# A change to a kernel

A Trainium2 kernel in raw Bass. Each change is traced through the code before it is run; then its result is given, and at the end why.

## The inputs

From the reference program:

~~~python
D_MODEL = 1024
BATCH = 1
SEQ = 256
DEPTH = 2
GRID_W = 64
CTX_LEN = 256
N_EVEN = (DEPTH + 1) // 2
N_ODD = DEPTH // 2
HEAD_DIM = 64
ATTN_HEADS = 8
KV_HEADS = 2
GQA_GROUP = ATTN_HEADS // KV_HEADS
WINDOW = 128
ATTN_BLOCK = 128
ROPE_BASE = 10000.0
GMLP_GROUPS = 8
GMLP_DIM = 64
CHUNK = 128
Q_W = ATTN_HEADS * HEAD_DIM
KV_W = KV_HEADS * HEAD_DIM
A_W = GMLP_GROUPS * GMLP_DIM
IN_W = Q_W + 2 * KV_W + 2 * A_W
MIX_W = Q_W + A_W
POOL_WINDOWS = (2, 4, 8, 16)
POOL_GROUPS = 4
POOL_DIM = D_MODEL // POOL_GROUPS
PEER_HEADS = 8
PEER_NKEYS = 128
PEER_EXPERTS = PEER_NKEYS * PEER_NKEYS
PEER_TOPK = 16
PEER_DKEY = 256
PEER_DHALF = PEER_DKEY // 2
PEER_BLOCK = 128
N_MOD = 6
EPS = 1e-6
DEPTH_2 = 1
NSA_HEADS = 8
NSA_KV_GROUPS = 2
NSA_HEADS_PER_GROUP = NSA_HEADS // NSA_KV_GROUPS
NSA_HEAD_DIM = 64
CMP_BLOCK = 32
CMP_STRIDE = 16
CMP_RATIO = CMP_BLOCK // CMP_STRIDE
CMP_HIDDEN = 256
SLC_BLOCK = 64
SLC_TOPK = 16
WINDOW_2 = 512
Q_BLOCK = 128
GLA_HEADS = 4
GLA_KEY_DIM = 64
def setup_inputs(seed=0):
    out = dict(first_inputs(seed))
    for name, value in second_inputs(seed + 1).items():
        if name != "x":
            out[name + "_2"] = value
    return out
def setup_inputs(seed=0):
    import zlib
    import numpy as np
    out = dict(_drawn_inputs(seed))
    spreads = {}
    factors = {'attn_sink': 8.0,
     'gmlp_b_s': 3.473,
     'pool_scale': 3.291,
     'cmp_pos_k_2': 64.0,
     'cmp_b1_k_2': 64.0,
     'cmp_b2_k_2': 64.0,
     'cmp_pos_v_2': 31.231,
     'cmp_b1_v_2': 28.04,
     'cmp_b2_v_2': 28.212,
     'gla_norm_g_2': 7.335,
     'b_grp_2': 28.96,
     'b_exp_2': 14.339,
     'g_final_2': 8.439,
     'cmp_w1_k_2': 3.696,
     'cmp_w2_k_2': 3.507,
     'g_ffn_2': 4.641}
    for name, (base, spread) in spreads.items():
        noise = np.random.default_rng([zlib.crc32(name.encode()), seed]).standard_normal(out[name].shape)
        drawn = base * np.exp(spread * noise) if base else spread * noise
        out[name] = __import__('jax').numpy.asarray(drawn.astype(out[name].dtype))
    for name, factor in factors.items():
        out[name] = (out[name] * factor).astype(out[name].dtype)
    return out
~~~

## The kernel

This version passes the check below. Parts that the changes do not touch are left out, as marked.

~~~python
from contextlib import ExitStack
import concourse.bass as bass
import numpy as np
from concourse import mybir
F32 = mybir.dt.float32
U32 = mybir.dt.uint32
I32 = mybir.dt.int32
ALU = mybir.AluOpType
ACT = mybir.ActivationFunctionType
AX = mybir.AxisListType.X
P = 128
T = 256
NT = T // P
D = 1024
KT = D // P
# ... lines 16 to 20 left out
PICKS = 128
# ... lines 22 to 37 left out
COL_AT, COL_W = offsets([
# ... lines 39 to 43 left out
NORMS = ["n1_0", "nctx", "n2_0", "n1_1", "n2_1", "nf1", "nmix", "nffn", "nf2"]
TURNS = ["t1_0", "tctx", "tcat", "t2_0", "t2_1", "tmix", "tzy", "tffn"]
# ... lines 46 to 66 left out
def query_no(l, s):
    return 9 * l + s + 2
def normed(tag, n):
    return NORM_ORDER.index((tag, n - 1)) + 1
def turned(tag, n):
    return 4 * TURNS.index(tag) + n
# ... lines 73 to 80 stand in the diff
QUARTERS.update({3 + 13 * i // 10: [(3 + i // 4, i % 4)] for i in range(20)})
QUERIED = {j: parts[-1][0] for j, parts in QUARTERS.items() if parts[-1][1] == 3}
def selections(l, m, head=1):
    return 9 * l + (m + 1 if m else head) + 1
PER = 2
GROUPS = PICKS * NT // PER
# ... lines 87 to 91 left out
def slot_free(l, n):
    return GROUPS * l + users(place_of(n), n)[-1] // PER + 1
# ... lines 94 to 145 left out
def program(nc, a, out):
    ctx = ExitStack()
    with ctx:
# ... lines 149 to 154 left out
        S = Sems()
        const = sb("const", [P, CONST_W])
        cols = sb("cols", [P, COL_W])
# ... lines 158 to 162 left out
        hT = sb("hT", [P, KT, T])
# ... lines 164 to 167 left out
        bank = [ctx.enter_context(nc.psum_tensor(f"bank{i}", [P, 512], F32)) for i in range(8)]
# ... lines 169 to 186 left out
        def col(name):
            at, n = COL_AT[name]
            return cols[:, at:at + n]
# ... lines 190 to 193 left out
        ones = cst("ones")
        band = cst("band").rearrange("p (k g t) -> p k g t", k=NT, g=4)
        wsT = col("wsT").rearrange("p (g q) -> p g q", g=8)
        keysT = col("keysT").rearrange("p (l s n) -> p l s n", l=2, s=2)
        wr = col("wr").rearrange("p (k n) -> p k n", k=KT)
        cv = Carve(0)
# ... lines 200 to 206 stand in the diff
        qk = m1(NT, 640)
        qT = m1(4, T)
        at_scs = m1.at
        scs = [m1(4, 512), h[:, :, :].rearrange("p a (b c) -> p (a b) c", b=2)]
        ctxn = Carve(at_scs)(NT, D)
        hcT = h[:, :, :].rearrange("p a b -> p (a b)").rearrange("p (k t) -> p k t", k=KT)
# ... lines 213 to 221 left out
        own = cst("band")
        cwin = own[:, 0:504].rearrange("p (k n) -> p k n", k=KT)
        mbias, mrows = own[:, 512:1024], own[:, 1024:1536]
        mrows1, mrows2 = rows[:, 8:520], rows[:, 556:1068]
        both = own[:, 1536:1792].rearrange("p (k n) -> p k n", k=KT)
        pat = cst("pat")
# ... lines 228 to 233 stand in the diff
        gt = arena[:, ARENA - 1024:ARENA].rearrange("p (a b) -> p a b", a=2)
        qb = pe_(4, 4, P)
        gx = qb.rearrange("p a b c -> p (a b c)")[:, 0:D].rearrange("p (a b) -> p a b", a=2)
        s16 = [pe_(16, P), gvec[:, :, :].rearrange("p a b -> p (a b)").rearrange("p (a b) -> p a b", b=P)]
        class Temps:
            def __init__(self, base):
# ... lines 240 to 257 left out
        def dealt(name, c, k=KT):
# ... lines 259 to 261 left out
        loads, slots, freed, wat = [], [], [], {}
        turn = list(range(RING))
        def enter(load, used, k=None):
            turn.append(turn.pop(0 if k is None else turn.index(k)))
            slots.append(turn[-1])
            loads.append(load)
            freed.append(used)
        def stream(tag, aps, used, places=None):
            wat[tag] = len(loads)
            for c, ap in enumerate(aps):
                enter(ap, used(c), places and places[c])
        lent = {}
        def lend(l):
            lent[l] = turn[0:2]
            for _ in range(2):
                enter(None, ("up_used", GROUPS * (l + 1)))
# ... lines 278 to 281 left out
        stream("mod0", [dealt("mod_w_0", c) for c in FIRST], lambda i: ("modp", i + 1))
        stream("in1", [dealt("attn_in_w", c) for c in range(4)],
               lambda c: (("pin1", 2), ("operands", operand("pctx", 2)), ("pin1", 6), ("pin1", 8))[c])
        def mod_row(r):
            return dealt("mod_w_0", 4 + r) if r < 8 else dealt("mod_w_1", r - 8)
        def query_used(l):
            return lambda c: ("pq", query_no(l, QUERY.index((c, 1))))
        stream("rows", [mod_row(r) for r in range(15)], lambda r: ("modp", 4 + r + 1), (0, 0, 1, 0, 1, 0, 2, 1, 0, 2, 1, 0, 3, 2, 1))
        stream("out1", [dealt("attn_out_w", c) for c in range(2)], lambda c: ("pout1", 3 + c), (0, 3))
        stream("wq0", [dealt("peer_w_q_0", 0)], query_used(0), (2,))
        stream("row_last", [mod_row(15)], lambda r: ("modp", 4 + 15 + 1), (1,))
        stream("wq0_more", [dealt("peer_w_q_0", c) for c in (1, 2)], lambda i: query_used(0)(i + 1), (1, 0))
# ... lines 294 to 306 stand in the diff
        stream("w1k", [dealt("cmp_w1_k_2", 0, 16)], lambda c: ("hid", 1))
        stream("w1v", [dealt("cmp_w1_v_2", 0, 16)], lambda c: ("hid", 1))
        stream("in2_fill", [dealt("w_in_2", c) for c in Z_ORDER[3:8]], lambda i: ("pin2", 2 * i + 8))
        stream("nsa", [dealt("w_proj_nsa_2", 0, 4)], lambda c: ("branch", 4))
        stream("in2_last", [dealt("w_in_2", c) for c in Z_ORDER[8:10]], lambda i: ("pin2", 2 * i + 18))
        stream("gla", [dealt("w_proj_gla_2", 0, 4)], lambda c: ("branch", 8))
        stream("out2", [dealt("w_out_2", c) for c in range(2)], lambda c: ("pout2", c + 3), (2, 1))
        def query_load(l, c):
            if c == 3:
                return wat[f"wq{l}_last"]
            return wat["wq0_more"] + c - 1 if l == 0 and c else wat[f"wq{l}"] + c
        def row_load(r):
            return wat["rows"] + r if r < 15 else wat["row_last"]
        def z_load(c):
            i = Z_ORDER.index(c)
            for tag, first in (("in2_last", 8), ("in2_fill", 3), ("in2_third", 2), ("in2", 0)):
                if i >= first:
                    return wat[tag] + i - first
        def slot(i):
            _, k, n = loads[i].shape
            return ring[:, slots[i], 0:k * n].rearrange("p (k n) -> p k n", k=k)
        w_landed = [S[f"w_landed{i}"] for i in range(RING)]
        def wait_weight(eng, i):
            eng.wait_ge(w_landed[slots[i]], 16 * sum(loads[j] is not None and slots[j] == slots[i] for j in range(i + 1)))
        def gslot(l, n):
            k = place_of(n)
            if k < 4:
                return G_arena[:, k]
# ... lines 335 to 361 left out
        xs = mo(KT, 2 * CAP)
# ... lines 363 to 422 left out
        def _(sp):
            def load_mod_bias():
                for c in range(4):
                    sp.dma_start(modb[32 * c:32 * c + 1], a["mod_b"][0:1, 512 * c:512 * c + 512]).then_inc(S["in_modb"], 16)
            def load_gain(i):
                if i >= 2:
                    sp.wait_ge(S["gain_used"], i - 1)
                sp.dma_start(gvec[:, i % 2, :], a["gains"][i:i + 1, :].to_broadcast([P, D])).then_inc(g_landed[i % 2], 16)
            def load_weight(i):
                earlier = [j for j in range(i) if slots[j] == slots[i]]
                if earlier:
                    sem, value = freed[earlier[-1]]
                    sp.wait_ge(S[sem], value)
                sp.dma_start(slot(i), loads[i]).then_inc(w_landed[slots[i]], 16)
            def load_weights(tag, n):
                for i in range(wat[tag], wat[tag] + n):
                    load_weight(i)
            load_weight(0)
            sp.dma_start(cols[:, 0:16], a["cols"][:, 0:16]).then_inc(S["in_c"], 16)
            sp.dma_start(const[:, 0:288], a["const"][:, 0:288]).then_inc(S["in_ident"], 16)
            sp.dma_start(x[:, :, :], a["x"].rearrange("(t p) d -> p t d", p=P)).then_inc(S["in_x"], 16)
            load_mod_bias()
            load_weight(1)
            load_gain(0)
            load_weight(2)
            load_weight(3)
            sp.dma_start(ctxn, a["ctx"].rearrange("(t p) d -> p t d", p=P)).then_inc(S["in_ctx"], 16)
            load_weight(wat["in1"])
            load_weight(wat["in1"] + 1)
            band_at = CONST_AT["band"][0]
            sp.dma_start(const[:, 288:band_at], a["const"][:, 288:band_at]).then_inc(S["in_const"], 16)
            sp.wait_ge(S["cB"], 1)
            sp.dma_start(mbias[0:8], a["mod_b"][0, 2048:6144].rearrange("(r n) -> r n", r=8)).then_inc(S["in_mbias"], 16)
            sp.dma_start(mbias[8:20], a["mod_b"][1, :].rearrange("(r n) -> r n", r=12)).then_inc(S["in_mbias"], 16)
            load_weight(wat["in1"] + 2)
            load_weight(wat["in1"] + 3)
            sp.dma_start(cols[:, 16:COL_W], a["cols"][:, 16:COL_W]).then_inc(S["in_cols"], 16)
            sp.dma_start(rows[:, 0:8], a["rows"][:, 0:8].to_broadcast([P, 8])).then_inc(S["in_rows"], 16)
            sp.dma_start(posi[:, :], a["pos3"]).then_inc(S["in_pos"], 16)
            load_gain(1)
            load_weights("rows", 15)
# ... lines 464 to 474 stand in the diff
            load_gain(4)
# ... lines 476 to 483 stand in the diff
            wait_gathered(sp, 1, PICKS * NT - 1)
            load_weights("in2", 2)
            load_weights("in2_third", 1)
            load_weights("w1k", 1)
            sp.dma_start(rows[:, 8:ROW_W], a["rows"][:, 8:ROW_W].to_broadcast([P, ROW_W - 8])).then_inc(S["in_rows"], 16)
            load_weights("w1v", 1)
            load_weights("in2_fill", 5)
            load_weights("nsa", 1)
            load_gain(7)
            load_weights("in2_last", 2)
            load_weights("gla", 1)
            load_weights("out2", 2)
            load_gain(8)
            def load_expert(i, j, k):
                w = ("w_gate_2", "w_up_2", "w_down_2")[j]
                sp.dma_start(w_moe[3 * k + j], a[w][2 * i + k]).then_inc(moe_landed[3 * k + j], 16)
            sp.wait_ge(S["branch"], 4)
            load_expert(0, 0, 1)
            sp.wait_ge(S["branch"], 8)
            load_expert(0, 0, 0)
            sp.wait_ge(S["zy"], 4)
            load_expert(0, 1, 1)
            load_expert(0, 2, 1)
            sp.wait_ge(S["pout2"], 4)
            load_expert(0, 1, 0)
            load_expert(0, 2, 0)
            for i in range(1, PAIRS):
                for j in range(3):
                    for k in range(2):
                        sp.wait_ge(S[("moe_g", "moe_u", "moe_y")[j]], 8 * i)
                        load_expert(i, j, k)
            for t in range(NT):
                sp.wait_ge(S["out_ready"], t + 1)
                sp.dma_start(out[P * t:P * t + P, :], h[:, t]).then_inc(S["stored"], 16)
            sp.wait_ge(S["stored"], 16 * NT)
        @block.gpsimd
        def _(pool):
            for l in range(2):
                for n in range(PICKS * NT):
# ... lines 523 to 525 left out
                    elif n == HEAD:
                        pool.wait_ge(S["idx_ready"], 9 * l + 2)
                    elif n % (2 * HEAD) == 0:
                        pool.wait_ge(S["idx_ready"], 9 * l + n // (2 * HEAD) + 2)
                    if users(place_of(n), n):
                        if n % PER == 0:
                            pool.wait_ge(S["up_used"], slot_free(l, n))
                    elif n == 4 and l == 0:
# ... lines 534 to 541 stand in the diff
                        S[f"gathered{place_of(n)}"], 16)
        @block.scalar
        def _(act_):
            link = Chain(act_, S["act_chain"])
            def evac(tag, dsts, banks, before=0):
                for k, (dst, src) in enumerate(zip(dsts, banks)):
# ... lines 548 to 559 left out
            def tile_sum(src, junk, t):
                act_.activation(junk[:, t], src[:, t], ACT.Square, accum_out=stat[:, t:t + 1]).then_inc(S["norm_sum"], 1)
            def tile_root(tag, t):
                act_.wait_ge(S["norm_mean"], rooted(tag, t))
                act_.activation(stat[:, 4 + t:5 + t], stat[:, 2 + t:3 + t], ACT.Sqrt).then_inc(S["norm_root"], 1)
            def root_table():
                act_.activation(stat[:, 12:13], ones[:, 0:1], ACT.Sqrt)
            def tile_turned_out(tag, t, dst=hT):
                for half in range(2):
                    g = 2 * t + half
                    act_.wait_ge(S["turned"], turned(tag, g + 1))
# ... lines 571 to 575 left out
            def mod_total_out(n):
                act_.wait_ge(S["mod"], 16 + n + 1)
                act_.activation(flat(mod)[:, 512 * n:512 * n + 512], bank[6][:, :], ACT.Copy).then_inc(S["mod_ev"], 1)
            act_.wait_ge(S["in_c"], 16)
            act_.activation(cols[:, 0:16], cols[:, 0:16], ACT.Silu).then_inc(S["silu_c"], 1)
            act_.wait_ge(S["in_ident"], 16)
            root_table()
            def first_out(i):
                act_.wait_ge(S["modp"], i + 1)
                act_.activation(mparts[:, i], bank[i % 2][:, :], ACT.Copy).then_inc(S["modp_ev"], 1)
                act_.wait_ge(S["mod"], i + 1)
                c = FIRST[i]
                act_.activation(flat(mod)[:, 512 * c:512 * c + 512], bank[2 + i % 2][:, :], ACT.Copy).then_inc(S["mod_ev"], 1)
            def context_out(i):
                act_.wait_ge(S["mod"], 4 + i + 1)
                c = FIRST[i]
                act_.activation(flat(modc)[:, 512 * c:512 * c + 512], bank[2 + i % 2][:, :], ACT.Copy).then_inc(S["mod_ev"], 1)
            def x_half_out(half):
                for t in range(NT):
                    act_.wait_ge(S["turned"], turned("t1_0", NT * half + t + 1))
# ... lines 596 to 655 left out
            for r in range(8):
                act_.wait_ge(S["mod"], 8 + r + 1)
                act_.activation(flat(mod)[:, 2048 + 512 * r:2560 + 512 * r], bank[r % 4][:, :], ACT.Copy).then_inc(S["mod_ev"], 1)
            transposes_out("tcat")
            def peer(l):
                tag = f"t2_{l}"
                def enter(t):
                    act_.wait_ge(S["x_mix"], NT * l + t + 1)
                    tile_sum(x, h, t)
                    tile_root(f"n2_{l}", t)
                def turned_out(g):
                    act_.wait_ge(S["turned"], turned(tag, g + 1))
                    act_.activation(hT[:, 4 * (g % 2):4 * (g % 2) + 4, P * (g // 2):P * (g // 2) + P],
                                    bank[g][:, :].rearrange("p (k t) -> p k t", k=4), ACT.Copy).then_inc(S["turned_ev"], 1)
                def query_out(s):
                    act_.wait_ge(S["pq"], query_no(l, s))
                    act_.activation(flat(qb[:, s % 4]), bank[4 + s % 2][:, :], ACT.Copy).then_inc(S["pq_ev"], 1)
                def head_out(hh):
                    act_.wait_ge(S["pq"], 9 * l + hh + 1)
                    act_.activation(flat(qb[:, 0])[:, 256 * hh:256 * hh + 256], bank[4 + hh][:, 0:256], ACT.Copy).then_inc(
                        S["pq_ev"], 1)
                    act_.wait_ge(S["ps"], 9 * l + hh + 1)
                    act_.activation(s16[0][:, 2 * hh:2 * hh + 2, :],
                                    bank[6][:, 256 * hh:256 * hh + 256].rearrange("p (a b) -> p a b", a=2),
                                    ACT.Copy).then_inc(S["ps_ev"], 1)
                def score_out(s):
                    c, t = QUERY[s]
                    act_.wait_ge(S["ps"], query_no(l, s))
# ... lines 684 to 687 left out
                    part = gate[:, t, 32 * c:32 * c + 32] if m else gate[:, 0, 16 * head:16 * head + 16]
                    act_.wait_ge(S["gate_in"], selections(l, m, head))
                    act_.activation(part, part, ACT.Exp).then_inc(S["gate_exp"], 1)
                enter(0)
                turned_out(0)
                turned_out(1)
                if l:
                    enter(1)
                head_out(0)
                head_out(1)
                gate_out(0, 0)
                if l == 0:
                    enter(1)
                query_out(1)
                def weigh(j):
                    t, at = PER * j // PICKS, PER * j % PICKS
                    part = act[:, t, at:at + PER]
                    act_.wait_ge(S["down_used"], GROUPS * l + j + 1)
                    link(act_.activation(part, part, ACT.Gelu_apprx_tanh))
                    if j in (0, 8) or j % HEAD == 0:
                        act_.wait_ge(S["gates"], selections(l, j // HEAD, j // 8))
                    for k in range(at, at + PER):
                        ins = act_.activation(act[:, t, k:k + 1], act[:, t, k:k + 1], ACT.Copy, scale=gate[:, t, k:k + 1])
                    link(ins)
                    if j >= 2:
                        act_.wait_ge(S["up_used"], GROUPS * l + j - 1)
# ... lines 714 to 716 left out
                for j in range(GROUPS):
# ... lines 718 to 734 left out
                    first = ("n1_1", "nf1")[l]
                    if (g, i) == (11, 0):
                        act_.wait_ge(S["x_peer"], NT * l + 1)
                        tile_sum(x, h, 0)
                    if (g, i) == (13, 0):
                        tile_root(first, 0)
                    if l and (g, i) == (14, 2):
                        act_.wait_ge(S["normed"], normed("nf1", 1))
                        tile_sum(x, h, 0)
                    if l and (g, i) == (15, 0):
                        tile_root("nmix", 0)
# ... lines 746 to 750 left out
            tile_sum(x, h, 1)
            tile_root("n1_1", 1)
# ... lines 753 to 758 left out
            tile_sum(x, h, 1)
            tile_root("nf1", 1)
            act_.wait_ge(S["normed"], normed("nf1", 2))
            tile_sum(x, h, 1)
            tile_root("nmix", 1)
# ... lines 764 to 871 left out
            for t in range(NT):
                act_.wait_ge(S["x_mix"], NT * 2 + t + 1)
                tile_sum(x, h, t)
                tile_root("nffn", t)
# ... lines 876 to 910 left out
            for t in range(NT):
                act_.wait_ge(S["x_moe"], t + 1)
                tile_sum(x, h, t)
                tile_root("nf2", t)
        @block.vector
        def _(v):
# ... lines 917 to 961 left out
            def top16(step, values, indices, scores, rows):
                for r in rows:
                    if step == 0:
                        ins = v.max(values(r)[:, 0:8], scores(r))
                    elif step == 1:
                        ins = v.max_index(indices(r)[:, 0:8], values(r)[:, 0:8], scores(r))
                    elif step == 2:
                        ins = v.match_replace(scores(r), values(r)[:, 0:8], scores(r), NEG)
                    elif step == 3:
# ... lines 971 to 988 left out
            link(v.memset(cwin, 0.0))
            link(v.memset(both, 0.0))
            v.memset(mbias, 0.0).then_inc(S["cB"], 1)
            v.wait_ge(S["silu_c"], 1)
            for k in range(2):
                v.tensor_copy(both[:, :, k:k + 1], cols[:, 8 * k:8 * k + 8].rearrange("p (a b) -> p a b", b=1)).then_inc(S["cB"], 1)
            v.tensor_copy(cwin[:, :, 31:32], cols[:, 0:8].rearrange("p (a b) -> p a b", b=1)).then_inc(S["cB"], 1)
# ... lines 996 to 1002 left out
            for half in range(2):
                v.wait_ge(S["mod_ev"], 2 * half + 2)
                scale = by_half(mod[:, 1], half)
                link(v.scalar_tensor_tensor(out=scale, in0=scale, scalar=1.0, in1=by_half(g1, half), op0=ALU.add, op1=ALU.mult))
                for t in range(NT):
# ... lines 1008 to 1010 left out
                    v.tensor_tensor(part, part, by_half(mod[:, 0], half), ALU.add).then_inc(S["normed" if half else "x1_half"], 1)
            rope = cst("rope").rearrange("p (t f) -> p t f", t=NT)
            def rope1(t, n, c0):
# ... lines 1014 to 1016 left out
                for axis in range(2):
# ... lines 1018 to 1027 left out
                    last = v.tensor_tensor(o2, o2, u2, ALU.add)
                    if axis:
                        last.then_inc(S["rope1"], 1)
                    else:
                        link(last)
# ... lines 1033 to 1123 left out
            v.wait_ge(S["modp"], 12)
            v.tensor_tensor(mrows, bank[7][:, :], mbias, ALU.add).then_inc(S["rows_made"], 1)
# ... lines 1126 to 1133 left out
            gain_into(mod[:, 4], "norm2_0").then_inc(S["gain_used"], 1)
            v.wait_ge(S["gain_used"], 2)
            def peer(l):
                def start(t):
                    v.wait_ge(S["x_mix"], NT * l + t + 1)
                    tile_mean(f"n2_{l}", t)
                    shifted(t)
                def shifted(t):
                    tile_norm(f"n2_{l}", t, x, h, mod[:, 4], mod[:, 3])
                add_tile(0, (4, 5) if l == 0 else (0, 1), mod[:, 2], ("pout1", "py_pool")[l], "x_mix")
                start(0)
                if l:
                    add_tile(1, (2, 3), mod[:, 2], "py_pool", "x_mix")
                    start(1)
                def top_k(m, step, h0=0, h1=2):
# ... lines 1149 to 1151 left out
                    if step == 0:
                        v.wait_ge(S["ps_ev"], query_no(l, QUERY.index((c, t))) if h1 == 2 else 9 * l + 1)
                    if step < 5:
                        top16(step, lambda r: v16[:, r // 2, r % 2], lambda r: i16[:, r], lambda r: s16[t][:, 4 * c + r], sides)
                    elif step == 5:
# ... lines 1157 to 1160 left out
                    elif step < 11:
                        top16(step - 6, lambda r: bv[:, r], lambda r: bp[:, r], lambda r: cand[:, r], range(h0, h1))
                    elif step == 11:
# ... lines 1164 to 1173 left out
                    elif step < 14:
# ... lines 1175 to 1193 left out
                def down(g):
                    t, hh = g // 8, g % 8
                    for k in range(HEAD):
# ... lines 1197 to 1204 left out
                        if l == 0 and (g, k) == (0, 0):
                            tile_mean("n2_0", 1)
# ... lines 1207 to 1219 left out
                        elif g < BLOCKS - 2 and n % 4 < 3 and n - n // 4 < STEPS:
                            top_k(g // 2 + 1, n - n // 4)
                        if g < BLOCKS - 2 and n == 24:
                            gates(g // 2 + 1)
                def add_experts(t):
                    v.wait_ge(S["up_used"], GROUPS * l + GROUPS // NT * (t + 1))
                    v.wait_ge(S["pq_ev"], query_no(l, 7))
                    if l:
                        v.wait_ge(S["mod_ev"], 16 + 12)
# ... lines 1229 to 1249 stand in the diff
                        tile_mean("n1_1", 0)
                    if l and g == 11:
                        tile_mean("nf1", 0)
                    if l and g == 13:
                        tile_gained("nf1", 0, x, wait_gain(v, "final_1"))
                    if l and g == 14:
                        tile_mean("nmix", 0)
                    if l == 0 and g == 14:
                        v.wait_ge(S["mod_ev"], 16 + 6)
                        gain_into(mod[:, 1], "norm1_1").then_inc(S["gain_used"], 1)
                        pool_scale = wait_gain(v, "pool")
                        v.tensor_tensor(mod[:, 2], mod[:, 2], pool_scale, ALU.mult).then_inc(S["gain_used"], 1)
                        v.wait_ge(S["gain_used"], 4)
                        tile_norm("n1_1", 0, x, h, mod[:, 1], mod[:, 0])
                if l == 0:
                    v.wait_ge(S["mod_ev"], 16 + 10)
                    gain_into(mod[:, 4], "norm2_1").then_inc(S["gain_used"], 1)
# ... lines 1267 to 1274 left out
            tile_norm("n1_1", 1, x, h, mod[:, 1], mod[:, 0])
# ... lines 1276 to 1446 left out
            last = b4[:, :, :, 63]
            for q in range(2):
                ins = v.tensor_tensor(gt2[:, q].rearrange("p (c s) -> p c s", s=64), bc(last[:, q], 2, 64), b4[:, q], ALU.subtract)
# ... lines 1450 to 1455 left out
            for i, n in enumerate(HALVES):
                b_first, b_later = halves(flat_b, n)
                first, later = halves(decays[i], n)
                border = bc(b_first[:, :, n - 1], 2, n)
                v.tensor_tensor(first, border, b_first, ALU.subtract)
# ... lines 1461 to 1473 left out
            for i, n in enumerate(HALVES):
                v.wait_ge(S["lev_exp"], i + 1)
                first, later = halves(decays[i], n)
                v.tensor_tensor(first, first, halves(flat(gkT), n)[0], ALU.mult)
# ... lines 1478 to 1571 left out
            add_out2(0, 1).then_inc(S["x_mix"], 1)
# ... lines 1573 to 1577 left out
            add_out2(1, 1).then_inc(S["x_mix"], 1)
# ... lines 1579 to 1656 left out
        def _(pe):
# ... lines 1658 to 1671 left out
            def tile_transposes(src, t):
                for half in range(2):
                    for q in range(4):
                        ins = pe.transpose(tile(bank[2 * t + half], q), tile(src[:, t], 4 * half + q), ident)
                    ins.then_inc(S["turned"], 1)
# ... lines 1677 to 1683 left out
            def project_out1(t, c):
                pe.wait_ge(S["turned_ev"], turned("tcat", 2 * t + 2))
                i = wat["out1"] + c
                wait_weight(pe, i)
                accumulate(bank[(4, 2)[t] + c][:, :], [(tile(hT[:, q], t), slot(i)[:, q]) for q in range(KT)]).then_inc(
                    S["pout1"], 1)
            def quartered(dst, column, w):
                for k in range(2):
                    for j in range(4):
# ... lines 1693 to 1711 stand in the diff
                wait_weight(pe, wat["mod0"] + i)
                if i >= 2:
                    pe.wait_ge(S["modp_ev"], i - 1)
                quartered(bank[i % 2], lambda q: both[:, q], slot(wat["mod0"] + i)).then_inc(S["modp"], 1)
            def first_total(i):
                pe.wait_ge(S["modp_ev"], i + 1)
# ... lines 1718 to 1720 left out
                pe.matmul(bank[2 + i % 2][:, :], rows_of(0), mparts[:, i], start=True, stop=False)
                pe.matmul(bank[2 + i % 2][:, :], ones[row:row + 1], modb[row:row + 1], start=False, stop=True).then_inc(
                    S["mod"], 1)
            def context_total(i):
# ... lines 1725 to 1729 left out
                pe.matmul(bank[2 + i % 2][:, :], rows_of(1), mparts[:, i], start=True, stop=False)
                pe.matmul(bank[2 + i % 2][:, :], ones[row:row + 1], modb[row:row + 1], start=False, stop=True).then_inc(
                    S["mod"], 1)
            def x_half(half):
                for t in range(NT):
# ... lines 1735 to 1737 left out
                    ins.then_inc(S["turned"], 1)
            def in_tiles(*tiles):
                for k in tiles:
                    i, n = wat["in1"] + k // 2, INC[k // 2][1]
# ... lines 1742 to 1745 left out
                    elif k == 4:
                        pe.wait_ge(S["a_s_ev"], 4)
                    elif k > 4:
                        pe.wait_ge(S["pin1_ev"], k)
                    accumulate(bank[IN_BANK[k]][:, 0:n], [(tile(hT[:, q], k % 2), slot(i)[:, q]) for q in range(KT)]).then_inc(
                        S["pin1"], 1)
            def row_parts(*rows):
                for r in rows:
                    i = row_load(r)
                    if r == 8:
                        pe.wait_ge(S["rows_made"], 1)
                    wait_weight(pe, i)
# ... lines 1758 to 1764 stand in the diff
            first_part(0)
            pe.wait_ge(S["in_modb"], 64)
            first_total(0)
            first_part(1)
            first_total(1)
            first_part(2)
# ... lines 1771 to 1775 left out
            pe.wait_ge(S["turned_ev"], turned("t1_0", 4))
# ... lines 1777 to 1780 left out
            pe.wait_ge(S["cB"], 4)
# ... lines 1782 to 1791 left out
            pe.wait_ge(S["turned_ev"], turned("tctx", 4))
            for t in range(NT):
                accumulate(bank[t][:, 0:256], [(tile(hcT[:, i], t), slot(wat["in1"] + 1)[:, i, 0:256]) for i in range(KT)]).then_inc(
# ... lines 1795 to 1843 left out
            for it in range(4):
# ... lines 1845 to 1858 left out
                elif it == 1:
# ... lines 1860 to 1863 left out
                elif it == 2:
# ... lines 1865 to 1869 left out
            pe.wait_ge(S["rows_made"], 1)
            pe.wait_ge(S["a_s_ev"], 16)
            pe.wait_ge(S["pin1_ev"], 8)
            for r in range(8):
                if r >= 4:
                    pe.wait_ge(S["mod_ev"], 8 + r - 3)
                pe.matmul(bank[r % 4][:, :], rows_of(r), mrows, start=True, stop=True).then_inc(S["mod"], 1)
            pe.wait_ge(S["mod_ev"], 16)
            pe.wait_ge(S["mixed"], NT)
            transposes("tcat", mixcat, "attn_o", per=2)
            pe.wait_ge(S["attn_o"], 4)
            project_out1(0, 0)
            project_out1(0, 1)
            project_out1(1, 0)
            def pool_bands(t):
                pe.wait_ge(S["normed"], normed("n1_1", t + 1))
                for k in range(8):
                    ins = pe.matmul(bank[4 + k // 2][:, 256 * (k % 2):256 * (k % 2) + 256], tile(h[:, t], k), band[:, t, k // 2],
                                    start=t == 0 and k % 2 == 0, stop=t == NT - 1, skip_group_check=True)
                    if t == NT - 1:
                        ins.then_inc(S["operands"], 1)
            def peer(l):
                tag, ready = f"t2_{l}", f"n2_{l}"
                def turn(t):
                    pe.wait_ge(S["normed"], normed(ready, t + 1))
                    for half in range(2):
# ... lines 1896 to 1898 left out
                        ins.then_inc(S["turned"], 1)
                def quarter(s, k):
                    c, t = QUERY[s]
                    i = query_load(l, c)
                    if k == 0:
                        if t == 0:
                            wait_weight(pe, i)
                        else:
                            pe.wait_ge(S["turned_ev"], turned(tag, 4))
                        pe.wait_ge(S["pq_ev"], query_no(l, max(s - 2, 0)))
                    ins = accumulate(tile(bank[4 + s % 2], k), [(tile(slot(i)[:, q], k), tile(hT[:, q], t)) for q in range(KT)])
# ... lines 1910 to 1917 stand in the diff
                        ins = pe.matmul(tile(bank[6 + s % 2], k), qb[:, s % 4, k], keysT[:, l, k % 2], start=True, stop=True)
                    ins.then_inc(S["ps"], 1)
                def first_query(hh):
                    i = wat[f"wq{l}"]
                    if hh == 0:
                        wait_weight(pe, i)
                        pe.wait_ge(S["turned_ev"], turned(tag, 2))
                    for k in range(2):
                        ins = accumulate(tile(bank[4 + hh], k),
                                         [(tile(slot(i)[:, q], 2 * hh + k), tile(hT[:, q], 0)) for q in range(KT)])
                    ins.then_inc(S["pq"], 1)
                def first_scores(hh):
                    pe.wait_ge(S["pq_ev"], 9 * l + hh + 1)
                    for k in range(2):
                        ins = pe.matmul(tile(bank[6], 2 * hh + k), qb[:, 0, 2 * hh + k], keysT[:, l, k], start=True, stop=True)
                    ins.then_inc(S["ps"], 1)
                turn(0)
                first_query(0)
                first_scores(0)
                if l == 0:
                    row_parts(15)
# ... lines 1939 to 1945 stand in the diff
                for j in range(GROUPS):
                    g, i = j // 8, j % 8
                    t = g // 8
                    if l == 0 and (g, i) == (BLOCKS - 1, 0):
                        pe.wait_ge(S["mod_ev"], 16 + 10)
                        pe.wait_ge(S["in_const"], 32)
                        pool_bands(0)
                    pe.wait_ge(S["diag_made"], GROUPS * l + j + 1)
                    for k in range(PER):
                        row = gslot(l, PER * j + k)[:, D:2 * D]
                        for c in range(2):
                            ins = pe.matmul(bank[2 * t + c][:, :], diag[:, PER * (j % 2) + k], row[:, 512 * c:512 * c + 512],
                                            start=j % (GROUPS // NT) == 0 and k == 0,
                                            stop=(j + 1) % (GROUPS // NT) == 0 and k == PER - 1, skip_group_check=True)
                    ins.then_inc(S["up_used"], 1)
                    if j == 0:
                        turn(1)
                    if j - 1 in QUERIED:
                        scores(QUERIED[j - 1])
# ... lines 1965 to 1975 stand in the diff
                        pe.wait_ge(S["normed"], normed("nmix", 1))
                        tile_transposes(h, 0)
            peer(0)
            pe.wait_ge(S["x_peer"], 1)
            keep_warm(8, 0)
            pool_bands(1)
            wait_weight(pe, wat["pool"])
            for t in range(NT):
                for c in range(2):
                    pe.wait_ge(S["operands_ev"], operand("ppool", 4 * c + 4))
                    for g in (2 * c, 2 * c + 1):
                        ins = accumulate(bank[2 * t + c][:, 256 * (g % 2):256 * (g % 2) + 256],
                                         [(tile(hT[:, 2 * g + i], t), slot(wat["pool"])[:, 2 * g + i]) for i in range(2)])
                    ins.then_inc(S["py_pool"], 1)
            peer(1)
            def z_tiles(*tiles):
                for n in tiles:
# ... lines 1993 to 1999 left out
                    accumulate(bank[Z_BANK[n]][:, 0:ZC[c][1]], [(tile(hT[:, q], t), slot(i)[:, q]) for q in range(KT)]).then_inc(
                        S["pin2"], 1)
            pe.wait_ge(S["turned_ev"], turned("tmix", 2))
# ... lines 2003 to 2006 left out
            pe.wait_ge(S["turned_ev"], turned("tmix", 4))
# ... lines 2008 to 2016 left out
            for kv in range(2):
                wait_weight(pe, wat["w1k"] + kv)
            for k in range(16):
                for kv in range(2):
                    ins = pe.matmul(bank[3][64 * kv:64 * kv + 64, 0:256], X[:, kv, k], slot(wat["w1k"] + kv)[:, k],
                                    start=k == 0, stop=k == 15, skip_group_check=True)
# ... lines 2023 to 2072 left out
            def values2(it):
# ... lines 2074 to 2079 left out
                for j in range(2):
                    pe.matmul(out[j], vcz[0:64, j], pcTs[t][0:64, pair], start=True, stop=False, skip_group_check=True)
                for i, (br, b) in enumerate(blocks):
                    for j in range(2):
                        a0 = (Z_VS, Z_VW)[br] + 64 * j
                        ins = pe.matmul(out[j], z[:, b, a0:a0 + 64], npT[:, i, j], start=False, stop=i == len(blocks) - 1,
                                        skip_group_check=True)
# ... lines 2087 to 2128 left out
            def project4(weight, ready, k):
                i = wat[weight]
# ... lines 2131 to 2137 left out
                accumulate(bank[4 + k][:, :], [(tile(zT[:, q], t), slot(i)[:, q, 512 * c:512 * c + 512]) for q in range(4)]
# ... lines 2139 to 2189 left out
            for t in range(NT):
                pe.wait_ge(S["AT"], 2 + 2 * len(HALVES))
                for q in range(2):
                    for c in (2 * t, 2 * t + 1):
                        if c:
                            pe.matmul(bank[t][:, 256 * q:256 * q + 256], QZ[:, q, c], st[:, c, q], start=c in (1, 2), stop=False,
                                      skip_group_check=True)
                    for hd in (2 * q, 2 * q + 1):
                        ins = pe.matmul(tile(bank[t], hd), AT[:, 4 * t + hd], z[:, t, Z_GV + P * hd:Z_GV + P * hd + P], start=False,
                                        stop=True, skip_group_check=True)
# ... lines 2200 to 2209 left out
            def out2(t, c, *parts):
                pe.wait_ge(S["turned_ev"], turned("tzy", 2 * t + 2))
                w = slot(wat["out2"] + c)
                wait_weight(pe, wat["out2"] + c)
                for q in parts:
                    ins = pe.matmul(bank[4 + 2 * c + t][:, :], tile(hT[:, q], t), w[:, q], start=q == 0, stop=q == KT - 1,
                                    skip_group_check=True)
                if KT - 1 in parts:
# ... lines 2218 to 2221 left out
            def route(t):
                pe.wait_ge(S["turned_ev"], turned("tffn", 2 * t + 2))
                accumulate(bank[4 + t][:, 0:36], [(tile(hT[:, i], t), wr[:, i]) for i in range(KT)]).then_inc(S["router"], 1)
# ... lines 2225 to 2228 left out
            out2(0, 0, *range(KT))
            turn_zy(1)
            out2(0, 1, *range(KT))
            out2(1, 0, *range(5))
            turn_ffn(0)
            out2(1, 0, *range(5, KT))
            route(0)
            out2(1, 1, *range(KT))
# ... lines 2237 to 2249 left out
            with pe.If(crowded == 0):
                def tokens(n):
# ... lines 2252 to 2254 left out
                    for q in range(KT):
                        ins = accumulate(tile(bank[q // 4], q % 4), [(tile(h[:, t], q), msel[:, t]) for t in range(NT)])
                    ins.then_inc(S["x_sel"], 1)
                def half_hidden(i, j):
                    for k in range(2):
                        pe.wait_ge(moe_landed[3 * k + j], streamed[3 * k + j] + 16 * (i + 1))
                    for q in range(KT):
                        for k in range(2):
                            ins = pe.matmul(bank[2 + j][CAP * k:CAP * k + CAP, :], xs[:, q, CAP * k:CAP * k + CAP],
                                            w_k[3 * k + j][:, q], start=q == 0, stop=q == KT - 1, skip_group_check=True)
                    ins.then_inc(S["moe_u" if j else "moe_g"], 8)
                def combine(i):
                    pe.wait_ge(S["selT_made"], i + 1)
                    for t in range(NT):
                        for c in range(2):
                            pe.wait_ge(S["ysb_made"], 2 * i + c + 1)
                            ins = pe.matmul(bank[4 + 2 * t + c][:, :], selT[:, t], ysb[:, c], start=i == 0, stop=i == PAIRS - 1,
                                            skip_group_check=True)
# ... lines 2273 to 2275 left out
                for i in range(PAIRS):
# ... lines 2277 to 2302 left out
                    for c in range(2):
                        for f in range(4):
                            for k in range(2):
                                ins = pe.matmul(bank[c][CAP * k:CAP * k + CAP, :], hsel[:, f, CAP * k:CAP * k + CAP],
                                                w_k[3 * k + 2][:, f, 512 * c:512 * c + 512], start=f == 0, stop=f == 3,
                                                skip_group_check=True)
                        ins.then_inc(S["moe_y"], 4)
                combine(PAIRS - 1)
            with pe.Else():
                with pe.Fori(0, 16) as e:
                    for k in range(2):
                        for f in range(4):
                            pe.wait_ge(S["hdn_made"], e * 8 + (4 * k + f + 1))
                            for j in range(2):
                                if f == 0:
                                    pe.wait_ge(moe_landed[3 * k + j], e * 16 + (streamed[3 * k + j] + 16))
                                accumulate(bank[f % 2 + 2 * j][:, 0:T],
                                           [(tile(w_k[3 * k + j][:, i], f), hT[:, i]) for i in range(KT)]).then_inc(
# ... lines 2321 to 2330 left out
def kernel(**inputs):
# ... lines 2332 to 2350 left out
    cols = np.concatenate([part[n] for n in COL_AT], 1)
# ... lines 2352 to 2370 left out
    arrays = {
        "x": f["x"][0], "ctx": f["ctx"][0], "const": shape_constants(), "cols": np.ascontiguousarray(cols), "rows": rows,
# ... lines 2373 to 2383 left out
~~~

## The check

Each version is built for the chip and then run in the instruction-level simulator with its race detector on. The run must end, and the outputs must be finite and agree with the reference within bounds. A version can fail by a data race, a semaphore race, a deadlock, NaN or inf, wrong values, a read of memory that it has not written, or a refusal by the build. The simulator fills memory that was never written with NaN and refuses most reads of bytes that still belong to an earlier tile.

## Change 1, to the kernel above

~~~diff
--- before.py
+++ after.py
@@ -73,8 +73,8 @@
 OPERANDS = {"tq1": 2, "pctx": 2, "tk1": 1, "ppool": 8, "tkc": 2, "th1": 1, "tq2": 4, "tgla": 3, "tkd": 2, "tgo": 2}
 SHADOW = 4
 STEPS = 15
-ROWS = 16
-LATE = [{SHADOW: 8, SHADOW + 1: 9}, {SHADOW: 10, SHADOW + 1: 11}]
+ROWS = 18
+LATE = (10, 11)
 TOTALS = [{SHADOW + 1 + c: c for c in range(10)}, {SHADOW + 3: 10, SHADOW + 4: 11}]
 QUERY = [(0, 0), (1, 0), (0, 1), (1, 1), (2, 0), (3, 0), (2, 1), (3, 1)]
 QUARTERS = {1: [(2, 0), (2, 1)], 2: [(2, 2), (2, 3)]}
@@ -200,7 +200,6 @@
         mod = cv(6, D)
         m1 = Carve(cv.at)
         hflat = hT.rearrange("p a b -> p (a b)")
-        cwin2 = hflat[:, 0:504].rearrange("p (k n) -> p k n", k=KT)
         proj = m1(NT, 1792)
         mixcat = m1(NT, D)
         mparts = mixcat.rearrange("p a (b n) -> p (a b) n", b=2)
@@ -228,6 +227,7 @@
         pe_ = Carve(cv.at)
         G_arena = pe_(4, 2 * D)
         idx_all = pe_(NT, PICKS).bitcast(U32)
+        lone = [G_arena[:, 2 * i:2 * i + 2].rearrange("p a b -> p (a b)").rearrange("p (k n) -> p k n", k=KT) for i in range(2)]
         gate = pe_(NT, PICKS)
         act = pe_(NT, PICKS)
         diag = pe_(4, P)
@@ -294,13 +294,11 @@
         turn[:] = [3, 2, 1, 0]
         lend(0)
         stream("wq0_last", [dealt("peer_w_q_0", 3)], lambda c: query_used(0)(3))
-        stream("late0", [mod_row(8 + c) for c in (8, 9)], lambda i: ("modp", 12 + 8 + i + 1))
         regain(0, 0)
         stream("pool", [dealt("pool_w", 0)], lambda c: ("py_pool", 4))
         stream("wq1", [dealt("peer_w_q_1", c) for c in range(3)], query_used(1))
         lend(1)
         stream("wq1_last", [dealt("peer_w_q_1", 3)], lambda c: query_used(1)(3))
-        stream("late1", [mod_row(8 + c) for c in (10, 11)], lambda i: ("modp", 12 + 10 + i + 1))
         stream("in2", [dealt("w_in_2", c) for c in Z_ORDER[0:2]], lambda i: ("pin2", i + 3))
         regain(1, 0)
         stream("in2_third", [dealt("w_in_2", c) for c in Z_ORDER[2:3]], lambda i: ("pin2", 2 * i + 6))
@@ -464,11 +462,13 @@
             load_weights("out1", 2)
             load_weights("wq0", 1)
             load_weights("row_last", 1)
+            sp.wait_ge(S["turned"], turned("tcat", 4))
+            for i in range(2):
+                sp.dma_start(lone[i], mod_row(16 + i)).then_inc(S["lone_landed"], 16)
             load_weights("wq0_more", 2)
             sp.wait_ge(S["rows_made"], 2)
             sp.dma_start(const[:, band_at:CONST_W], a["const"][:, band_at:CONST_W]).then_inc(S["in_const"], 16)
             load_weights("wq0_last", 1)
-            load_weights("late0", 2)
             sp.wait_ge(S["idx_ready"], 9)
             load_gain(2)
             load_gain(3)
@@ -476,8 +476,9 @@
             sp.wait_ge(S["up_used"], GROUPS)
             load_weights("pool", 1)
             load_weights("wq1", 3)
+            for i in range(2):
+                sp.dma_start(lone[i], mod_row(8 + LATE[i])).then_inc(S["lone_landed"], 16)
             load_weights("wq1_last", 1)
-            load_weights("late1", 2)
             sp.wait_ge(S["idx_ready"], 18)
             load_gain(5)
             load_gain(6)
@@ -534,8 +535,10 @@
                         pool.wait_ge(S["pout1"], 4)
                     elif n == 2 * EARLY_SLOTS:
                         pool.wait_ge(S["pq"], query_no(l, QUERY.index((0, 1))))
-                    elif l and n == 0:
-                        pool.wait_ge(S["up_used"], GROUPS * l)
+                    elif n == 0:
+                        pool.wait_ge(S["modp"], 4 + 18 + 2 * l)
+                        if l:
+                            pool.wait_ge(S["up_used"], GROUPS * l)
                     pool.indirect_dma_start(
                         out=gslot(l, n), out_offset=None, in_=a["experts"],
                         in_offset=bass.IndirectOffsetOnAxis(ap=idx_all[:, t, at:at + 1], axis=0)).then_inc(
@@ -1229,21 +1232,19 @@
                     for c in range(2):
                         link(v.tensor_tensor(gx[:, c], bank[2 * t + c][:, :], mod[:, 5, 512 * c:512 * c + 512], ALU.mult))
                     v.tensor_tensor(x[:, t], x[:, t], flat(gx), ALU.add).then_inc(S["x_peer"], 1)
+                if l:
+                    link(v.memset(cwin, 0.0))
+                    v.tensor_copy(cwin[:, :, 31:32], cols[:, 0:8].rearrange("p (a b) -> p a b", b=1)).then_inc(S["cB"], 1)
                 for step in range(STEPS):
                     top_k(0, step, 0, 1)
-                if l == 0:
-                    v.wait_ge(S["modp"], 4 + ROWS)
+                v.wait_ge(S["modp"], 4 + 18 + 2 * l)
+                if l:
+                    v.tensor_tensor(mrows2, mrows1, bank[7][:, :], ALU.add).then_inc(S["rows_made"], 1)
+                else:
                     v.tensor_tensor(mrows1, bank[7][:, :], mbias, ALU.add).then_inc(S["rows_made"], 1)
                     add_tile(1, (2, 3), mod[:, 2], "pout1", "x_mix")
                 for g in range(BLOCKS):
                     down(g)
-                    if g == SHADOW - 1:
-                        v.wait_ge(S["pq"], query_no(l, 7))
-                        link(v.memset(cwin2, 0.0))
-                        v.tensor_copy(cwin2[:, :, 31:32], cols[:, 0:8].rearrange("p (a b) -> p a b", b=1)).then_inc(S["cB"], 1)
-                    if g == SHADOW + 2:
-                        v.wait_ge(S["modp"], 4 + 18 + 2 * l)
-                        v.tensor_tensor(mrows2, mrows1, bank[7][:, :], ALU.add).then_inc(S["rows_made"], 1)
                     if g == 9:
                         add_experts(0)
                     if l == 0 and g == 12:
@@ -1693,19 +1694,18 @@
                         ins = pe.matmul(dst[32 * j:32 * j + 32, :], column(2 * j + k), w[:, 2 * j + k],
                                         start=k == 0, stop=k == 1, skip_group_check=True)
                 return ins
-            def late_row(l, c):
-                i, r = wat[f"late{l}"] + c % 2, 8 + c
-                wait_weight(pe, i)
+            def lone_row(i, r, first, last):
+                pe.wait_ge(S["lone_landed"], 16 * (i + 1))
                 for k in range(2):
                     for j in range(4):
-                        ins = pe.matmul(bank[7][32 * j:32 * j + 32, :], cwin2[:, 2 * j + k, 31 - r:63 - r], slot(i)[:, 2 * j + k],
-                                        start=c % 2 == 0 and k == 0, stop=c % 2 == 1 and k == 1, skip_group_check=True)
+                        ins = pe.matmul(bank[7][32 * j:32 * j + 32, :], cwin[:, 2 * j + k, 31 - r:63 - r], lone[i % 2][:, 2 * j + k],
+                                        start=first and k == 0, stop=last and k == 1, skip_group_check=True)
                 ins.then_inc(S["modp"], 1)
             def mod_total(n):
-                pe.wait_ge(S["rows_made"], 2 if n < 8 else 3 if n < 10 else 4)
+                pe.wait_ge(S["rows_made"], 2 if n < 10 else 3)
                 if n:
                     pe.wait_ge(S["mod_ev"], 16 + n)
-                pe.matmul(bank[6][:, :], rows_of(8 + n), mrows1 if n < 8 else mrows2, start=True, stop=True).then_inc(S["mod"], 1)
+                pe.matmul(bank[6][:, :], rows_of(8 + n), mrows1 if n < 10 else mrows2, start=True, stop=True).then_inc(S["mod"], 1)
             def rows_of(r):
                 return pat[:, r:r + 1].to_broadcast([P, P])
             def first_part(i):
@@ -1758,7 +1758,7 @@
                     for k in range(2):
                         for j in range(4):
                             ins = pe.matmul(bank[7][32 * j:32 * j + 32, :], cwin[:, 2 * j + k, 31 - r:63 - r], slot(i)[:, 2 * j + k],
-                                            start=r == 0 and k == 0, stop=r in (7, ROWS - 1) and k == 1, skip_group_check=True)
+                                            start=r == 0 and k == 0, stop=r == 7 and k == 1, skip_group_check=True)
                     ins.then_inc(S["modp"], 1)
             pe.wait_ge(S["in_ident"], 16)
             pe.wait_ge(S["cB"], 3)
@@ -1910,8 +1910,8 @@
                     if k == 3:
                         ins.then_inc(S["pq"], 1)
                 def scores(s):
-                    if l == 0 and s == 1:
-                        pe.wait_ge(S["rows_made"], 2)
+                    if s == 1:
+                        pe.wait_ge(S["rows_made"], 2 + l)
                     pe.wait_ge(S["pq_ev"], query_no(l, s))
                     pe.wait_ge(S["ps_ev"], query_no(l, max(s - 2, 0)))
                     for k in range(4):
@@ -1939,7 +1939,13 @@
                 first_query(1)
                 first_scores(1)
                 if l == 0:
+                    lone_row(0, 16, False, False)
+                    lone_row(1, 17, False, True)
                     project_out1(1, 1)
+                else:
+                    pe.wait_ge(S["cB"], 5)
+                    for i in range(2):
+                        lone_row(2 + i, 8 + LATE[i], i == 0, i == 1)
                 for k in range(4):
                     quarter(1, k)
                 scores(1)
@@ -1965,11 +1971,8 @@
                     for part in QUARTERS.get(j, ()):
                         quarter(*part)
                     if (g, i) == (SHADOW, 7):
-                        pe.wait_ge(S["cB"], 5 + l)
                         pe.wait_ge(S["pq_ev"], query_no(l, 7))
                         pe.wait_ge(S["ps_ev"], query_no(l, 7))
-                    if i == 7 and g in LATE[l]:
-                        late_row(l, LATE[l][g])
                     if i == 3 and g in TOTALS[l]:
                         mod_total(TOTALS[l][g])
                     if l and (g, i) == (BLOCKS - 1, 6):
~~~

### Trace

1. The hunks, in order.
   - Constants: `ROWS` goes 16 to 18; `LATE` becomes `(10, 11)`.
   - `cwin2`, a view of `hT`, is removed.
   - `lone`, two views of `G_arena`, is added.
   - Ring streams `late0` and `late1` are removed.
   - SP gains a wait on `turned` and two pairs of DMAs into `lone`, all on `lone_landed`; the late ring loads go.
   - Pool waits on `modp` before pick 0 of each layer.
   - DVE rebuilds `cwin` in layer 1, and the `mrows1`/`mrows2` adds move to the start of each layer.
   - PE: `late_row` becomes `lone_row` (bank 7, `lone_landed`, `modp`); `mod_total` gets new `rows_made` values; the `stop` of `row_parts` changes; `scores(1)` waits in both layers; the lone rows run near the start of each `peer(l)`.

2. Shapes. `G_arena = pe_(4, 2 * D)` is 4 x 2048 words. `G_arena[:, 2 * i:2 * i + 2]` is 4096 words, which is KT = 8 by 512, the shape that the row weights had in a ring slot. For r = 16 the stationary slice is `cwin[..., 15:47]`, and for r = 19 it is `12:44`. Width 63 holds both, and column 31 lands on row r. These stationary operands are legal SBUF inputs of 128 partitions and 32 columns. The bounds hold.

3. Does the first pair of DMAs overwrite live bytes? `pe_` and `m1` both start at `cv.at`, so `lone` covers `proj` (3584 words), `mixcat` (2048), `qk` (1280), `qT` (1024) and the start of `scs[0]`. SP waits on `turned("tcat", 4)` = 4*2 + 4 = 12. PE makes that count from `transposes("tcat", mixcat, ...)`, after `pe.wait_ge(S["mixed"], NT)`, so the mixed result has been read by then. Some carvings and attention lines are left out; the printed lines show no later reader of these names.

4. Can that wait deadlock? Ahead of it SP has loaded `out1`, `wq0` and `row_last`. Slot 1's last earlier user is row 14, freed at `modp` 19. PE reaches tcat without anything that SP loads after the wait. `wq0_more` follows and is needed only later, inside `peer(0)`. No cycle shows.

5. Counts of `modp`. Four first parts and rows 0 to 15 give 20. `lone_row(0, 16, ...)` and `lone_row(1, 17, ...)` give 22, and the layer 1 pair gives 24. DVE and Pool wait on `4 + 18 + 2 * l` = 22 and 24. `rows_made` runs 1, 2, 3; `scores(1)` waits on `2 + l`, and `mod_total` on 2 for n < 10 and 3 otherwise. These agree.

6. Bank 7 and the values. In layer 0, rows 8 to 17 accumulate with no new start; then `mrows1` = bank 7 + `mbias`, which holds biases for all 20 rows. In layer 1 the first lone row has `start` in each quadrant, so the bank is overwritten: row 18, then row 19 added. `mrows2` = `mrows1` + bank 7 gives rows 18 and 19 bias plus product. `scores(1)` writes bank 7 only after `rows_made`. The earlier `pool_bands` contents have been evacuated, because PE waits `operands_ev` up to `operand("ppool", 8)` before the last `py_pool`. The accumulation closes.

7. `cwin` lies in the `band` constant. In layer 0 SP loads the band only after `rows_made` 2, which follows `modp` 22, so the lone rows have read `cwin`. In layer 1 the DVE memset follows `add_tile(..., "py_pool", ...)`, and PE raises `py_pool` after both `pool_bands` calls. PE then waits `cB` 5: 1 + 2 + 1 earlier, plus the new copy. This closes.

8. The second pair of lone DMAs follows `sp.wait_ge(S["up_used"], GROUPS)`, 128. That count means that PE has used every layer 0 row, and each such matmul waited on `diag_made`, downstream of the DVE dot products. Pool's layer 1 gathers start only after `modp` 24, so the arena is not refilled while PE reads `lone`. Layer 0 gathers wait on 22 likewise, and later picks follow on the same queue. Closed.

9. Removing the late streams could shift ring slots. The body of `regain` and the lines after `lend` are left out, so the rotation cannot be fully formed. Both `slot` and `wait_weight` derive from the same `slots` list, so loads and waits stay consistent with each other. No fault is printed here.

10. Semaphore `lone_landed`. SP issues, with nothing between the two trips:
   `for i in range(2): sp.dma_start(lone[i], mod_row(16 + i)).then_inc(S["lone_landed"], 16)`.
   PE waits `pe.wait_ge(S["lone_landed"], 16 * (i + 1))`: for i = 0 that is 16, for i = 1 it is 32. Can increments of the second DMA meet the first wait? Both DMAs are in flight together: SP does not wait on `lone_landed` between them, and PE raises nothing that SP needs first. The Trainium skill's page on DMA says that a DMA raises its semaphore by up to 16 separate engine completions, that completion is not FIFO per issuing engine, and that two DMAs in flight sharing a semaphore let a wait for 16·(k+1) pass before DMA k has fully landed. For example, 10 increments from `lone[0]` plus 6 from `lone[1]` reach 16, while PE reads all of `lone[0]`.

11. Could another wait order the pair? Before `lone_row(0, ...)` PE waits for `wq0`, `row_last` and query evacuations, which use other semaphores and say nothing about `lone[0]`. In layer 1, waits of 48 and 64 face the same pair pattern; the first pair is complete by then, since the wait of 32 was met. The wait of 32 itself is sound, being the whole total, but the wait of 16 precedes it. Compare `w_landed[slots[i]]`, `g_landed[i % 2]` and `moe_landed[3 * k + j]`, one semaphore per destination, and `in_modb`, shared by four DMAs but awaited only at its full total of 64. The new semaphore has neither form.

12. Weighing. Shapes, counts, bank 7, `cwin` and the arena close on the printed lines. The wait on 16 of `lone_landed` is ambiguous on every schedule, because its two producers are unordered. A read of unlanded weights would be the consequence, but the ambiguous wait comes first. The forecast is a semaphore race at `lone_row(0, 16, False, False)`.

Verdict before the run: it fails with a semaphore race (chance of passing: 8 in 100).

### Result

The version failed with a semaphore race.

~~~text
SemaphoreRace: PE (I-9767) waits for semaphore $123 lone_landed >= 16, which can be met by SP (I-120) (incremented it to 16) and also by SP (I-121) (incremented it to 32): on hardware the wait may pass after either.
~~~

## Trying a fix

Step 10 found this. I-9767 is PE's wait for 16 on `lone_landed`; I-120 and I-121 are SP's unordered DMAs into `lone[0]` and `lone[1]`. Layer 1's wait for 48 repeats it. Waiting for whole pair totals, 32 and 64, cures both, as 64 does for `in_modb`.

~~~diff
--- before.py
+++ after.py
@@ -1696,5 +1696,5 @@
                 return ins
             def lone_row(i, r, first, last):
-                pe.wait_ge(S["lone_landed"], 16 * (i + 1))
+                pe.wait_ge(S["lone_landed"], 32 * (i // 2 + 1))
                 for k in range(2):
                     for j in range(4):
~~~

The four calls now wait for 32, 32, 64 and 64, so both DMAs of a pair count. The second pair starts only after `up_used` reaches 128, which PE raises after the waits for 32, so its increments cannot meet them. SP issues each pair without a wait between, so no deadlock is added. What remains is a hidden fault in the ring rotation or the arena overlays, whose lines are partly left out. Chance of passing: 84 in 100.

The patched version passed the check.

The run confirms that the patch cures the fault: each of the four waits now counts its whole pair, in the simulator (the patched version was not run on a chip). It adds a little more order than the first row of a pair needs, since row 16 or 18 now also waits for `lone[1]`. The change is otherwise kept. A semaphore for each `lone` view, in the form of `g_landed[i % 2]`, would let the first row of a pair start without `lone[1]`.

## Why change 1 failed

A wait for part of a total that two DMAs in flight share does not say which of them has landed; only the full total does. The rule comes from the message and from the Trainium skill's page on DMA. Before the change `late_row` used `wait_weight`, whose semaphore belongs to one ring slot. On a chip PE could therefore read stale words of `lone[0]` as weights (not run).

The trace in hindsight. The forecast was right, and step 10 decided it. Step 11 correctly found that the total of 32 is sound and that no other wait orders the pair. One detail of step 1 is false, though nothing rests on it: only the `mrows2` add moves, while the `mrows1` add keeps its place and now waits for `modp` 22 instead of 20. Recounted: `modp` 4 + 16 + 2 = 22, then 24; `turned` 4*2 + 4 = 12; `cB` 4, then 5; the lone waits were 16, 32, 48, 64 and in the patched version are 32, 32, 64, 64. Steps 3 and 9 leaned on left-out lines (arena readers, the body of `regain`). The patched version keeps the arena views and the ring streams of the change, so only its passing run in the simulator settles those doubts.

To carry over. When a change puts two DMAs that can be in flight together on one semaphore, check whether any consumer waits for less than the full total; if so, the consumer must wait for the full total, or each destination needs its own semaphore, or the issuer must wait between the loads, either until the first has landed or for something that the consumer raises after its wait.
